# A change to a kernel

A Trainium2 kernel in raw Bass. Each change is traced through the code before it is run; then its result is given, and at the end why.

## The inputs

From the reference program:

~~~python
D_MODEL = 1024
BATCH = 1
SEQ = 256
DEPTH = 1
N_META = 16
CONV_CH = D_MODEL
CONV_WIDTH = 31
RET_HEADS = 4
RET_DK = 256
RET_DV = 512
RET_CHUNK = 128
ROPE_BASE = 10000.0
COLS_CONV = 2 * CONV_CH
COLS_Q = RET_HEADS * RET_DK
COLS_K = RET_HEADS * RET_DK
COLS_V = RET_HEADS * RET_DV
COLS_G = RET_HEADS * RET_DV
COLS_GATE = 2 * D_MODEL
PROJ_COLS = COLS_CONV + COLS_Q + COLS_K + COLS_V + COLS_G + COLS_GATE
N_EXPERTS = 32
TOP_K = 4
D_EXPERT = D_MODEL
SWIGLU_LIMIT = 7.0
SWIGLU_ALPHA = 1.702
EXPERT_BLOCK = 128
EPS = 1e-5
kernel_name = "hybrid_conv_retention_moe_block"
_drawn_inputs = setup_inputs
def setup_inputs(seed: int = 0) -> dict:
    key = jax.random.key(seed)
    ks = jax.random.split(key, 24)
    f32 = jnp.float32
    nrm = lambda k, shape, scale: jax.random.normal(k, shape, f32) * scale
    gain = lambda k, shape: 1.0 + 0.02 * jax.random.normal(k, shape, f32)
    return {
        "x": jax.random.normal(ks[0], (BATCH, SEQ, D_MODEL), f32),
        "meta_tokens": nrm(ks[1], (N_META, D_MODEL), 1.0),
        "norm_mix_w": gain(ks[2], (DEPTH, D_MODEL)),
        "w_in": nrm(ks[3], (DEPTH, D_MODEL, PROJ_COLS), D_MODEL ** -0.5),
        "conv_dw_w": nrm(ks[4], (DEPTH, CONV_WIDTH, CONV_CH), CONV_WIDTH ** -0.5),
        "conv_dw_b": nrm(ks[5], (DEPTH, CONV_CH), 0.02),
        "conv_ln_w": gain(ks[6], (DEPTH, CONV_CH)),
        "conv_ln_b": nrm(ks[7], (DEPTH, CONV_CH), 0.02),
        "w_conv_out": nrm(ks[8], (DEPTH, CONV_CH, D_MODEL), CONV_CH ** -0.5),
        "b_conv_out": nrm(ks[9], (DEPTH, D_MODEL), 0.02),
        "ret_gn_w": gain(ks[10], (DEPTH, RET_HEADS * RET_DV)),
        "w_ret_out": nrm(ks[11], (DEPTH, RET_HEADS * RET_DV, D_MODEL), (RET_HEADS * RET_DV) ** -0.5),
        "w_mix_out": nrm(ks[12], (DEPTH, D_MODEL, D_MODEL), D_MODEL ** -0.5),
        "norm_ffn_w": gain(ks[13], (DEPTH, D_MODEL)),
        "w_router": nrm(ks[14], (DEPTH, D_MODEL, N_EXPERTS), D_MODEL ** -0.5),
        "b_router": nrm(ks[15], (DEPTH, N_EXPERTS), 0.01),
        "w_gate_up": nrm(ks[16], (DEPTH, N_EXPERTS, D_MODEL, 2 * D_EXPERT), D_MODEL ** -0.5),
        "b_gate_up": nrm(ks[17], (DEPTH, N_EXPERTS, 2 * D_EXPERT), 0.02),
        "w_down": nrm(ks[18], (DEPTH, N_EXPERTS, D_EXPERT, D_MODEL), D_EXPERT ** -0.5),
        "b_down": nrm(ks[19], (DEPTH, N_EXPERTS, D_MODEL), 0.02),
        "norm_final_w": gain(ks[20], (D_MODEL,)),
    }
def setup_inputs(seed=0):
    import zlib
    import numpy as np
    out = dict(_drawn_inputs(seed))
    spreads = {}
    factors = {'b_gate_up': 5.497, 'b_down': 6.367, 'norm_final_w': 2.958}
    for name, (base, spread) in spreads.items():
        noise = np.random.default_rng([zlib.crc32(name.encode()), seed]).standard_normal(out[name].shape)
        drawn = base * np.exp(spread * noise) if base else spread * noise
        out[name] = __import__('jax').numpy.asarray(drawn.astype(out[name].dtype))
    for name, factor in factors.items():
        out[name] = (out[name] * factor).astype(out[name].dtype)
    return out
~~~

## The kernel

This version passes the check below. Parts that the changes do not touch are left out, as marked.

~~~python
from contextlib import ExitStack
import concourse.bass as bass
from concourse import mybir
F32 = mybir.dt.float32
I32 = mybir.dt.int32
U32 = mybir.dt.uint32
R32 = mybir.dt.float32r
BF16 = mybir.dt.bfloat16
ALU = mybir.AluOpType
ACT = mybir.ActivationFunctionType
AX_X = mybir.AxisListType.X
P = 128
D = 1024
KC = D // P
META = 16
REAL = 256
TT = REAL // P
TALL = META + REAL
TAPS = 31
PADL = TAPS - 1 - META
HEADS = 4
DK = 256
DV = 512
VC = DV // P
UNIT = 256
HID = 512
NE = 32
TOPK = 4
SLOTS = 64
MAXB = 48
LOADS = 12
AHEAD = 4
PLACES = 16
FIXED = 28
HW = KC * UNIT // 2
HS = 4
PARTS = 3
EPS = 1e-5
LIMIT = 7.0
ALPHA = 1.702
TAP0, LNW, LNB, BCO, GNW = 0, 256, 264, 272, 280
NPAR = 296
class Chain:
    def __init__(self, eng, sem):
        self.eng, self.sem, self.base, self.n = eng, sem, 0, 0
    def did(self, ins):
        ins.then_inc(self.sem, 1)
        self.n += 1
    def wait(self, back=0):
        self.eng.wait_ge(self.sem, self.base + (self.n - back))
    def enter(self, i, per):
        self.start, self.per = self.base + self.n, per
        self.base, self.n = i * per + self.start, 0
    def leave(self, trips):
        assert self.n == self.per, (self.n, self.per)
        self.base, self.n = self.start + trips * self.per, 0
def build_block(nc, a, out):
    with ExitStack() as ctx:
        def sb(name, shape, dt=F32):
            return ctx.enter_context(nc.sbuf_tensor(name, shape, dt))
        def sem(name):
            return ctx.enter_context(nc.semaphore(name))
        pb = ctx.enter_context(nc.psum_tensor("pb", [P, 8, 512], F32))
        n_parts, n_rt, n_scratch = 2 * KC * TALL, 5 * VC * REAL, 11296
        late_w = sb("late_w", [P, n_parts + n_rt])
# ... lines 66 to 75 left out
        bias3 = sb("bias3", [P, 3 * D], BF16)
        pick_e = sb("pick_e", [P, SLOTS], BF16)
        eid = sb("eid", [P, SLOTS])
        par = sb("par", [P, NPAR])
        ident = sb("ident", [P, P])
        ones = sb("ones", [P, P])
        before = sb("before", [P, P])
# ... lines 83 to 102 left out
        def pair_of(rows, n):
            views = [parts[0:rows, pair_at[0] + c * n:pair_at[0] + (c + 1) * n] for c in range(2)]
            pair_at[0] += 2 * n
            return views
        nhi, nlo = (v.rearrange("p (k n) -> p k n", k=KC) for v in pair_of(P, KC * TALL))
        gslot = stat[:, 21:22]
        xT = ubuf[:, 0:512].rearrange("p (k n) -> p k n", k=KC)
        actT = ubuf[:, 512:1024].rearrange("p (s c n) -> p s c n", s=2, c=4)
# ... lines 111 to 113 left out
        at = [0]
        def tmp(*shape):
            n = 1
            for s in shape:
                n *= s
            v = flat[:, at[0]:at[0] + n]
            at[0] += n
            assert at[0] <= n_scratch
            if len(shape) == 2:
                v = v.rearrange("p (a b) -> p a b", a=shape[0])
            return v
# ... lines 125 to 152 left out
        gatehot = flat[:, 0:TT * SLOTS].rearrange("p (a b) -> p a b", a=TT)
# ... lines 154 to 156 left out
        gates = flat[:, 1792:1792 + REAL]
        pick = flat[:, 2048:3072]
        act = pick[0:SLOTS, :].rearrange("p (s n) -> p s n", s=2)
        at[0] = 3072
# ... lines 161 to 201 left out
        w_used = sem("w_used")
        lgt_read = sem("lgt_read")
        hid_done = sem("hid_done")
        min_rdy, clip_rdy, sig_rdy, prod_rdy, act_rdy = (
            sem(n) for n in ("min_rdy", "clip_rdy", "sig_rdy", "prod_rdy", "act_rdy"))
        turned, at_rdy = sem("turned"), sem("at_rdy")
        down_done, y_rdy, scat_done = sem("down_done"), sem("y_rdy"), sem("scat_done")
        ght_done, gslot_rdy, hotT_rdy = sem("ght_done"), sem("gslot_rdy"), sem("hotT_rdy")
        hot_rdy, gathered, xt_rdy = sem("hot_rdy"), sem("gathered"), sem("xt_rdy")
        gh_rdy, sel_rdy, sel_used, slot_step = sem("gh_rdy"), sem("sel_rdy"), sem("sel_used"), sem("slot_step")
# ... lines 212 to 217 left out
        w_gu, w_dn = a["w_gate_up"], a["w_down"]
        def expert_src(e, of, i):
            if isinstance(e, int):
                return of[e, i, :, :]
            return of[bass.ds(e, 1), i, :, :].rearrange("o p n -> p (o n)")
        UC = D // UNIT
        U_A, U_B = 0, UC
        U_Q, U_K, U_V, U_G, U_GA, U_GB = 2 * UC, 3 * UC, 4 * UC, 6 * UC, 8 * UC, 9 * UC
        GATE0 = 2 * UC + 6 * HEADS
        RET0, CONV0 = GATE0 + 2 * UC, GATE0 + 3 * UC
        LRET, LCONV, LMIX = RET0, RET0 + 2 * UC, RET0 + 3 * UC
        def place(u):
            s = (u + 4) % 6
            return s, sum(1 for v in range(u + 1) if (v + 4) % 6 == s)
        def bank_sems(f):
            return (b_full, b_free) if f % 2 else (a_full, a_free)
        def m_raw(u, c):
            s = place(u)[0]
            return ring[:, s, :, :].rearrange("p a b -> p (a b)")[:, c * HW:(c + 1) * HW]
        def place_at(n, count=1):
            if n < 4:
                return split_w[:, n * 2 * D:(n + count) * 2 * D]
            if n < 8:
                return late_w[:, (n - 4) * 2 * D:(n - 4 + count) * 2 * D]
            first = n_scratch - 4 * D + (n - 8) * 2 * D
            return work[:, first:first + count * 2 * D]
        block = ctx.enter_context(nc.Block())
        @block.sync
        def _(sp):
            def load(u, src, col):
                s = place(u)[0]
                if u >= 6:
                    before_ = u - 6
                    if before_ < RET0:
                        sp.wait_ge(m_lo, 2 * before_ + 2)
                    elif before_ < LMIX:
                        f = RET0 + (before_ - LRET) // 2 if before_ < LCONV else CONV0 + before_ - LCONV
                        sp.wait_ge(bank_sems(f)[0], 2 * (f // 2) + 2)
                sp.dma_start(ring[:, s, :, :], src[:, :, col * UNIT:col * UNIT + UNIT]).then_inc(landed[s], 16)
            def four(i, e):
                b = (i - 1) // 3
                of, q, d = ((w_gu, 0, 0), (w_gu, 1, 0), (w_dn, 0, 0))[i % 3] if i else (w_gu, 0, 0)
                x = e + (b + 1 if i % 3 == 0 else b) if i else 0
                sp.dma_start(place_at(4 * (i % 4), 4), expert_src(x, of, q)).then_inc(e_in[i % 4], 16)
            def used(i):
                b = (i - 1) // 3
                return LOADS * b + (14, 8, 16)[i % 3] if i else AHEAD
            def later_pair(n, e, of, i):
                sp.dma_start(place_at(AHEAD + n, 2), expert_src(e, of, i // 4)[:, i % 4 * 2 * D:(i % 4 + 2) * 2 * D]).then_inc(l_in[n // 2], 16)
            xr = a["x"][0].rearrange("(t p) n -> p t n", p=P)
            sp.dma_start(hm[0:META, :], a["meta_tokens"]).then_inc(meta_in, 16)
            sp.dma_start(hx[:, 0, :], xr[:, 0, :]).then_inc(x_in, 16)
            sp.dma_start(wmb, a["norm_mix_w"][0:1, :].to_broadcast([P, D])).then_inc(wmb_in, 16)
# ... lines 271 to 312 left out
            trips = (fours - 5) // 12
            sp.wait_ge(w_used, used(0))
            four(4, 0)
            with sp.Fori(0, trips) as g:
                for i in range(5, 17):
                    sp.wait_ge(w_used, 4 * LOADS * g + used(i - 4))
                    four(i, 4 * g)
            for i in range(5 + 12 * trips, fours):
                sp.wait_ge(w_used, used(i - 4))
                four(i, 0)
            sp.wait_ge(table_done, 4)
            rounds = sp.value_load(nblocks[0:1, 0:1], min_val=NE - 1 - FIXED, max_val=MAXB - 2 - FIXED)
            last = sp.value_load(nblocks[0:1, 1:2], min_val=NE - 1, max_val=MAXB - 2)
            def reload(b, n, e, of, j):
                sp.wait_ge(w_used, LOADS * b + (AHEAD + (FIXED - 1) * LOADS + max(n + 2, 12 if n == 8 else 0)))
                later_pair(n, e, of, j)
            with sp.Fori(0, rounds) as b:
                e0 = sp.value_load(table[0:1, bass.ds(b + (FIXED + 1), 1)], min_val=0, max_val=NE - 1)
                e1 = sp.value_load(table[0:1, bass.ds(b + (FIXED + 2), 1)], min_val=0, max_val=NE - 1)
                reload(b, 0, e0, w_gu, 4)
                reload(b, 2, e0, w_gu, 6)
                reload(b, 4, e0, w_dn, 0)
                reload(b, 6, e1, w_gu, 0)
                reload(b, 8, e1, w_gu, 2)
                reload(b, 10, e0, w_dn, 2)
            el = sp.value_load(table[0:1, bass.ds(last + 1, 1)], min_val=0, max_val=NE - 1)
            reload(rounds, 0, el, w_gu, 4)
            reload(rounds, 2, el, w_gu, 6)
            reload(rounds, 4, el, w_dn, 0)
            reload(rounds, 6, el, w_dn, 2)
# ... lines 343 to 348 left out
        def _(pool):
            pool.memset(ident[:, :], 0.0).then_inc(consts, 1)
            pool.memset(ones[:, :], 1.0).then_inc(consts, 1)
            pool.memset(before[:, :], 1.0).then_inc(consts, 1)
# ... lines 353 to 358 left out
            pool.iota(iota_s[:, :], [[1, SLOTS]], base=1, channel_multiplier=0,
                      allow_small_or_imprecise_dtypes=True).then_inc(consts, 1)
            pool.iota(iota_e[:, :], [[1, NE]], base=0, channel_multiplier=0,
                      allow_small_or_imprecise_dtypes=True).then_inc(consts, 1)
            pool.iota(iota_b[:, :], [[1, MAXB]], base=0, channel_multiplier=0,
                      allow_small_or_imprecise_dtypes=True).then_inc(consts, 1)
            pool.memset(upad[:, :, 0:PADL], 0.0).then_inc(consts, 1)
            pool.memset(sg[:, :, :], 0.0).then_inc(consts, 1)
            pool.memset(yn[:, :, :], 0.0).then_inc(yn_done, 1)
            pool.memset(stat[:, 18:20], 0.0).then_inc(rope_done, 1)
            def rsqrt(o, v, n):
                return pool.tensor_tensor(o, v, mhalf[0:v.shape[0], 0:1].to_broadcast([v.shape[0], n]), ALU.pow)
# ... lines 371 to 387 left out
        def _(pe):
            def copyT(o, i, n):
                return pe.transpose(o, i, ident[0:n, 0:n])
# ... lines 391 to 402 left out
            def project(u, f, rhs):
                s, use = place(u)
                full, free = bank_sems(f)
                pe.wait_ge(landed[s], 16 * use)
                pe.wait_ge(free, 2 * (f // 2 + 1))
                for j in range(2):
                    for k in range(KC):
                        ins = pe.matmul(pb[:, 2 * (f % 2) + j, 0:REAL], ring[:, s, k, j * P:(j + 1) * P], rhs[:, k, :],
                                        start=(k == 0), stop=(k == KC - 1))
                    ins.then_inc(full, 1)
# ... lines 413 to 433 left out
            def turn_y(h1):
                pe.wait_ge(yn_done, 2 * h1 - 1)
                for c in range(VC):
                    for t in range(TT):
                        ins = copyT(pb[:, 4 + 3 * (c // 2), (c % 2) * REAL + t * P:(c % 2) * REAL + (t + 1) * P],
                                    yn[:, t, c * P:(c + 1) * P], P)
                    ins.then_inc(yt_done, 1)
# ... lines 441 to 481 left out
            def channel_sum(bank, src, done):
                for k in range(KC):
                    ins = pe.matmul(pb[:, bank, 0:REAL], ones[:, :], src[:, k, :], start=(k == 0), stop=(k == KC - 1))
                ins.then_inc(done, 1)
# ... lines 486 to 511 left out
            def turn_h2(t, half):
                pe.wait_ge(hw_done, 2 * t + half + 1)
                for k in range(4 * half, 4 * half + 4):
                    ins = copyT(pb[:, 4 + 2 * t + half, (k % 4) * P:(k % 4 + 1) * P], hw[:, t, k * P:(k + 1) * P], P)
                ins.then_inc(x2t, 1)
            def router(t, half):
                pe.wait_ge(x2e, 2 * t + half + 1)
                for k in range(4 * half, 4 * half + 4):
                    ins = pe.matmul(pb[:, 4, t * NE:(t + 1) * NE], xn2T[:, k, t * P:(t + 1) * P], wr[:, k, :],
                                    start=(k == 0), stop=(k == KC - 1))
                if half:
                    ins.then_inc(lgt, 1)
            def gather_first(t, bank):
                pe.wait_ge(xf_rdy, t + 1)
                pe.wait_ge(hot_rdy, t + 1)
                for k in range(KC):
                    ins = pe.matmul(pb[:, bank, k * SLOTS:(k + 1) * SLOTS], hw[:, t, k * P:(k + 1) * P], hot1[:, t, :],
                                    start=True, stop=True)
                return ins
            pe.wait_ge(a_free, 50)
            for t in range(TT):
                if t:
                    pe.wait_ge(b_free, 50)
                for n in range(UC):
                    s, use = place(LMIX + n)
                    pe.wait_ge(landed[s], 16 * use)
                    for k in range(KC):
                        if t == 0 and n == 0 and k in (0, KC - 2):
                            pe.wait_ge(merged, KC if k else KC - 2)
                        ins = pe.matmul(pb[:, 2 * t + n // 2, n % 2 * UNIT:(n % 2 + 1) * UNIT], yret[:, k, t * P:(t + 1) * P],
                                        ring[:, s, k, :], start=(k == 0), stop=(k == KC - 1))
# ... lines 543 to 551 left out
            pe.wait_ge(h2_done, 2)
            pe.matmul(pb[:, 0, 0:NE], before[:, :], mask[:, 0, :], start=True, stop=True).then_inc(rank_done, 1)
            for half in range(2):
                turn_h2(1, half)
# ... lines 556 to 560 left out
            pe.wait_ge(route, 2)
            pe.matmul(pb[:, 1, 0:NE], before[:, :], mask[:, 1, :], start=False, stop=True).then_inc(rank_done, 1)
            gather_first(1, 7).then_inc(gathered, 1)
            pe.matmul(pb[:, 0, NE:2 * NE], ones[:, :], mask[:, 0, :], start=True, stop=False)
            pe.matmul(pb[:, 0, NE:2 * NE], ones[:, :], mask[:, 1, :], start=False, stop=True).then_inc(rank_done, 1)
            def gather():
                for k in range(KC):
                    for n in range(PARTS * TT):
                        ins = pe.matmul(pb[:, 7, k * SLOTS:(k + 1) * SLOTS], x3[:, n % PARTS, n // PARTS, k * P:(k + 1) * P],
                                        onehot[:, n // PARTS, :], start=(n == 0), stop=(n == PARTS * TT - 1))
                ins.then_inc(gathered, 1)
            def fixed_unit(g, j):
                def at(n):
                    which, part = {0: (0, n), 1: (2, n - 6) if n > 5 else (1, n - 4), 2: (1, n - 8) if n > 9 else (2, n - 6)}[n // 4]
                    i = 3 * j + 1 + which
                    pe.wait_ge(e_in[i % 4], 48 * g + 16 * (i // 4 + 1))
                    return place_at(4 * (i % 4) + part)
                return at
            def later_unit(i):
                def at(n):
                    pe.wait_ge(l_in[n // 2], 16 * i + 16)
                    return place_at(AHEAD + n)
                return at
            def first_unit(n):
                pe.wait_ge(e_in[0], 16)
                return place_at(n)
            def hidden(s, at, n0, n=None):
                bank = 4 + s
                if n is not None:
                    pe.wait_ge(min_rdy, n)
                    pe.wait_ge(clip_rdy, n)
                for u in range(2):
                    pe.matmul(pb[u * SLOTS:(u + 1) * SLOTS, bank, :], pick_e[:, :],
                              bias3[:, u * D + s * HID:u * D + (s + 1) * HID],
                              start=True, stop=False, skip_group_check=True)
                for i in range(4):
                    w = at(n0 + i).rearrange("p (k n) -> p k n", k=2)
                    for k in range(2):
                        for u in range(2):
                            ins = pe.matmul(pb[u * SLOTS:(u + 1) * SLOTS, bank, :], xT[:, 2 * i + k, :],
                                            w[:, k, u * HID:(u + 1) * HID], start=False,
                                            stop=(i == 3 and k == 1), skip_group_check=True)
                    ins.then_inc(w_used, 1)
            def turn_act(s, n):
                pe.wait_ge(act_rdy, n)
                for c in range(4):
                    o, i = pb[:, 7, c * SLOTS:(c + 1) * SLOTS], act[:, s, c * P:(c + 1) * P]
                    if c:
                        ins = pe.transpose(o, i, ident[0:SLOTS, 0:SLOTS])
                    else:
                        pe.matmul(o, i, ident[0:SLOTS, 0:SLOTS], start=True, stop=True)
                ins.then_inc(turned, 1)
            def down(s, at, n0):
                for i in range(2):
                    w = at(n0 + i).rearrange("p (k n) -> p k n", k=2)
                    for k in range(2):
                        for c in range(2):
                            ins = pe.matmul(pb[c * SLOTS:(c + 1) * SLOTS, 6, :], actT[:, s, 2 * i + k, :],
                                            w[:, k, c * HID:(c + 1) * HID], start=False,
                                            stop=(s == 1 and i == 1 and k == 1), skip_group_check=True)
                    ins.then_inc(w_used, 1)
                return ins
            def down_bias():
                for c in range(2):
                    ins = pe.matmul(pb[c * SLOTS:(c + 1) * SLOTS, 6, :], pick_e[:, :],
                                    bias3[:, 2 * D + c * HID:2 * D + (c + 1) * HID],
                                    start=True, stop=False, skip_group_check=True)
                ins.then_inc(sel_used, 1)
            def turn_gates():
                for t in range(TT):
                    for c in range(2):
                        ins = pe.matmul(pb[c * SLOTS:(c + 1) * SLOTS, 7, t * P:(t + 1) * P], gatehot[:, t, :], ident[:, :],
                                        start=True, stop=True, skip_group_check=True)
                ins.then_inc(ght_done, 1)
            def scatter(stop):
                for t in range(TT):
                    for c in range(2):
                        rows = slice(c * SLOTS, (c + 1) * SLOTS)
                        ins = pe.matmul(pb[:, 2 * t + c, :], hotT[rows, t * P:(t + 1) * P], ysb[rows, :],
                                        start=False, stop=stop, skip_group_check=True)
                return ins
            pe.wait_ge(b3_step, 6)
            pe.wait_ge(zeroed, 1)
            pe.wait_ge(xt_rdy, 1)
            pe.wait_ge(sel_rdy, 1)
            hidden(0, first_unit, 0)
            pe.wait_ge(table_done, 4)
            pe.wait_ge(h2_done, 4)
            for t in range(TT):
                for c in range(2):
                    pe.matmul(pb[:, 2 * t + c, :], ident[:, :], hx[:, t, c * 512:(c + 1) * 512],
                              start=True, stop=False, skip_group_check=True)
            pe.wait_ge(x3_rdy, PARTS + 1)
            rounds = pe.value_load(nblocks[0:1, 0:1], min_val=NE - 1 - FIXED, max_val=MAXB - 2 - FIXED)
            last = pe.value_load(nblocks[0:1, 1:2], min_val=NE - 1, max_val=MAXB - 2)
            def first_half(b, at, more):
                hidden(1, at, 0, 2 * b + 1)
                if more:
                    pe.wait_ge(hot_rdy, 2 * b + 4)
                    gather()
                pe.wait_ge(hotT_rdy, b + 1)
                pe.wait_ge(y_rdy, b + 1)
                scatter(False).then_inc(scat_done, 1)
                if more:
                    pe.wait_ge(xt_rdy, b + 2)
                turn_act(0, 2 * b + 1)
                down_bias()
                pe.wait_ge(at_rdy, 2 * b + 1)
                down(0, at, 4)
                pe.wait_ge(gh_rdy, 2 * b + 2)
                turn_gates()
            def second_half(b, at, n0):
                pe.wait_ge(gslot_rdy, b + 1)
                turn_act(1, 2 * b + 2)
                pe.wait_ge(at_rdy, 2 * b + 2)
                down(1, at, n0)
            def whole(b, at):
                first_half(b, at, True)
                pe.wait_ge(sel_rdy, b + 2)
                hidden(0, at, 6, 2 * b + 2)
                second_half(b, at, 10)
            with pe.Fori(0, FIXED // 4) as g:
                for j in range(4):
                    whole(4 * g + j, fixed_unit(g, j))
            with pe.Fori(0, rounds) as i:
                whole(i + FIXED, later_unit(i))
            first_half(last, later_unit(rounds), False)
            second_half(last, later_unit(rounds), 6)
            pe.wait_ge(hotT_rdy, last + 2)
            pe.wait_ge(y_rdy, last + 2)
            scatter(True).then_inc(acc_done, 1)
        @block.scalar
        def _(sc):
            rows = {0: a["conv_dw_w"][0].rearrange("w (c p) -> (w c) p", p=P)}
# ... lines 695 to 700 left out
            for t in range(3):
# ... lines 702 to 708 left out
                sc.activation(junk1[0:rows_, :], hm[0:META, :] if t == 2 else hx[:, t, :], ACT.Square,
                              accum_out=stat[0:rows_, t:t + 1]).then_inc(sq_done, 1)
            for q in range(3):
                sc.dma_start(brows[q * NE:(q + 1) * NE, 0:2 * D], a["b_gate_up"][0]).then_inc(bias_in, 16)
# ... lines 713 to 717 left out
            def bias_part(rows):
                sc.activation(bias3[rows, :], brows[rows, :], ACT.Copy).then_inc(b3_step, 1)
            def high(u, c):
                s, use = place(u)
                if c == 0:
                    sc.wait_ge(landed[s], 16 * use)
                if u >= 2:
                    if c == 0:
                        sc.wait_ge(m_used, u - 1)
                    else:
                        sc.wait_ge(bank_sems(u)[0], 2 * (u // 2))
                sc.activation(whi[:, 2 * (u % 2) + c, :], m_raw(u, c), ACT.Copy).then_inc(m_hi, 1)
            for u in range(2):
                for c in range(2):
                    high(u, c)
            sc.wait_ge(cols, 3)
            sc.activation(par[:, 0:P], pb[:, 0, 0:P], ACT.Copy).then_inc(a_free, 1)
            sc.activation(par[:, P:NPAR], pb[:, 0, P:NPAR], ACT.Copy).then_inc(a_free, 1)
            for t in range(3):
                sc.wait_ge(cols, 4 + t)
# ... lines 738 to 740 left out
                else:
                    src = pb[:, 1, 0:KC * META].rearrange("p (k n) -> p k n", n=META)
                    dst = nhi[:, :, 0:META]
                sc.activation(dst, src, ACT.Copy).then_inc(colse, 1)
            sc.wait_ge(bias_in, 16 * 6)
            bias_part(slice(0, 3 * NE))
# ... lines 747 to 817 left out
            sc.wait_ge(h2_done, 2)
            sc.activation(junk2, hx[:, 0, :], ACT.Square, accum_out=stat[:, 0:1]).then_inc(sq_done, 1)
            def evacuate(t, half):
                sc.wait_ge(x2t, 2 * t + half + 1)
                sc.activation(xn2T[:, 4 * half:4 * half + 4, t * P:(t + 1) * P],
                              pb[:, 4 + 2 * t + half, :].rearrange("p (k n) -> p k n", n=P), ACT.Copy).then_inc(x2e, 1)
            def square_half(half):
                sc.wait_ge(h2_done, 3 + half)
                sc.wait_ge(sq_done, 4 + half)
                sc.activation(junk2[:, 0:512], hx[:, 1, half * 512:(half + 1) * 512], ACT.Square,
                              accum_out=stat[:, 2 - half:3 - half]).then_inc(sq_done, 1)
            def normalize(t):
                sc.wait_ge(pow_done, 4 + t)
                sc.wait_ge(x2t, 2 * t + 2)
                sc.activation(hw[:, t, :], hw[:, t, :], ACT.Copy, scale=stat[:, 6 + t:7 + t]).then_inc(xf_rdy, 1)
            def first_part(t):
                sc.wait_ge(xf_rdy, t + 1)
                sc.activation(x3[:, 0, t, :], hw[:, t, :], ACT.Copy).then_inc(x3_rdy, 1)
            evacuate(0, 0)
            evacuate(0, 1)
# ... lines 838 to 845 left out
            for t in range(TT):
                sc.wait_ge(shift_done, t + 1)
                sc.activation(gate4[:, t, :], gate4[:, t, :], ACT.Exp, accum_out=stat[:, 10 + t:11 + t]).then_inc(exp_done, 1)
            for q in range(1, PARTS):
                sc.wait_ge(xr_rdy, q)
                sc.activation(x3[:, q, :, :], hw[:, :, :], ACT.Copy).then_inc(x3_rdy, 1)
            sc.wait_ge(table_done, 4)
            last = sc.value_load(nblocks[0:1, 1:2], min_val=NE - 1, max_val=MAXB - 2)
            def sigmoid(n):
                sc.wait_ge(min_rdy, n + 1)
                sc.activation(sig, hg, ACT.Sigmoid, scale=ALPHA).then_inc(sig_rdy, 1)
            def act_turned(s, n):
                sc.wait_ge(turned, n)
                sc.activation(actT[:, s, :, :], pb[:, 7, 0:4 * SLOTS].rearrange("p (c n) -> p c n", n=SLOTS),
                              ACT.Copy).then_inc(at_rdy, 1)
            def slot_gates(b):
                sc.wait_ge(ght_done, b + 1)
                sc.wait_ge(hotT_rdy, b + 1)
                sc.activation(gates, pb[:, 7, 0:REAL], ACT.Copy, accum_out=gslot).then_inc(gslot_rdy, 1)
            def weigh(b, used):
                sc.wait_ge(w_used, used)
                sc.wait_ge(scat_done, b + 1)
                sc.wait_ge(gslot_rdy, b + 1)
                sc.activation(ysb, pb[:, 6, :], ACT.Copy, scale=gslot).then_inc(y_rdy, 1)
            sigmoid(1)
            with sc.Fori(0, last) as b:
                sc.activation(stat[:, 20:21], mhalf[:, :], ACT.Sigmoid)
                sigmoid(2 * b + 2)
                act_turned(0, 2 * b + 1)
                slot_gates(b)
                act_turned(1, 2 * b + 2)
                sigmoid(2 * b + 3)
                weigh(b, LOADS * b + 16)
            sigmoid(2 * last + 2)
            act_turned(0, 2 * last + 1)
            slot_gates(last)
            act_turned(1, 2 * last + 2)
            weigh(last, LOADS * last + 12)
            sc.wait_ge(acc_done, 1)
            for t in range(TT):
                if t:
                    sc.wait_ge(sq_done, 6 + t)
                sc.activation(junk2, pb[:, 2 * t:2 * t + 2, :].rearrange("p a b -> p (a b)"), ACT.Square,
                              accum_out=stat[:, t:t + 1]).then_inc(sq_done, 1)
        @block.vector
        def _(dve):
            def variance(t, rows, n):
                dve.wait_ge(sq_done, n)
                dve.tensor_scalar(stat[0:rows, 3 + t:4 + t], stat[0:rows, t:t + 1], 1.0 / D, EPS, ALU.mult,
                                  ALU.add).then_inc(vr_done, 1)
            dve.memset(bias3[3 * NE:P, :], 0.0).then_inc(zeroed, 1)
            for c in (22, 23):
                dve.memset(stat[:, c:c + 1], 0.0).then_inc(b_free, 1)
# ... lines 899 to 907 left out
            def low(u, c):
                dve.wait_ge(m_hi, 2 * u + c + 1)
                dve.tensor_tensor(wlo[:, 2 * (u % 2) + c, :], m_raw(u, c), whi[:, 2 * (u % 2) + c, :].bitcast(F32),
                                  ALU.subtract).then_inc(m_lo, 1)
# ... lines 912 to 924 left out
            dve.wait_ge(b3_step, 1)
            dve.tensor_tensor(brows, brows, bias3[0:3 * NE, :], ALU.subtract).then_inc(b3_step, 1)
            dve.wait_ge(consts, 9)
            taps = par[:, 0:256].rearrange("p (w c) -> p w c", c=KC)
            gn = Chain(dve, gn_step)
            rope = Chain(dve, rope_step)
            def gated_input(i):
                for j in range(2):
                    dve.wait_ge(b_full, 2 * i + (1 + j))
                    dve.wait_ge(a_free, 2 * i + (3 + j))
                    dve.tensor_tensor(upad[:, 2 * i + j, PADL:PADL + TALL], pb[:, 2 + j, 0:TALL],
                                      sigb[:, j, :], ALU.mult).then_inc(b_free, 1)
# ... lines 937 to 964 left out
            def gate_y(h):
                h1 = h + 2
                dve.wait_ge(a_free, 6 * h1 + 4)
                dve.wait_ge(b_free, 6 * h1 + 4)
                for c in range(VC):
                    dve.wait_ge(yt_done, 4 * h1 - (2 if c < 2 else 0))
                    w = par[:, GNW + h * VC + c:GNW + h * VC + c + 1]
                    dve.scalar_tensor_tensor(out=rT[:, (h + 1) * VC + c, :],
                                             in0=pb[:, 4 + 3 * (c // 2), (c % 2) * REAL:(c % 2 + 1) * REAL], scalar=w,
                                             in1=sg[:, c, :], op0=ALU.mult, op1=ALU.mult).then_inc(rt_done, 1)
            def decayed(h):
                dve.wait_ge(sc_done, 3 * h + 2)
                dve.tensor_tensor(sA, pb[:, 7, 0:REAL], decay[:, h, 0:REAL], ALU.mult).then_inc(s_done, 1)
                dve.tensor_tensor(sM[0:META, :], pb[0:META, 7, REAL:2 * REAL],
                                  decay[0:META, h, META:TALL], ALU.mult).then_inc(s_done, 1)
            def decayed_late(h):
                dve.wait_ge(sc_done, 3 * h + 3)
                dve.tensor_tensor(sB, pb[:, 4, 0:P], decay[:, h, 0:P], ALU.mult).then_inc(s_done, 1)
# ... lines 983 to 997 left out
            def group_norm(h):
                dve.wait_ge(gp_done, h + 1)
                for t in range(TT):
                    dve.tensor_scalar(yn[:, t, :], pb[:, 5 + t, :], bmv[:, t, 0:1], stat[:, 18 + t:19 + t],
                                      ALU.subtract, ALU.mult).then_inc(yn_done, 1)
# ... lines 1003 to 1075 left out
            def gated_ret(r):
                f = RET0 + r
                full, free = bank_sems(f)
                dve.wait_ge(b_free, 2 * GATE0 // 2 + 2 * r + 4)
                for j in range(2):
                    dve.wait_ge(full, 2 * (f // 2) + 1 + j)
                    dve.tensor_tensor(yret[:, 2 * r + j, :], pb[:, 2 * (f % 2) + j, 0:REAL], sgb[:, 2 * r + j, :],
                                      ALU.mult).then_inc(free, 1)
# ... lines 1084 to 1118 left out
            def residual(t, half):
                part = slice(half * 512, (half + 1) * 512)
                dve.wait_ge(mix_done, 4 * t + 2 * half + 2)
                dve.tensor_tensor(hx[:, t, part], hx[:, t, part], pb[:, 2 * t + half, :], ALU.add).then_inc(h2_done, 1)
                dve.wait_ge(nwb_in, 32)
                dve.wait_ge(h2_done, 2 * t + half + 1)
                dve.tensor_tensor(hw[:, t, part], hx[:, t, part], nwb[:, 0, part], ALU.mult).then_inc(hw_done, 1)
            rt = Chain(dve, route_step)
            def do(ins):
                rt.did(ins)
                rt.wait()
# ... lines 1130 to 1144 left out
            def settle(t):
                dve.wait_ge(rank_done, t + 1)
                do(dve.scalar_tensor_tensor(out=slot[:, t, :], in0=pb[:, t, 0:NE], scalar=1.0, in1=mask[:, t, :],
                                            op0=ALU.add, op1=ALU.mult))
                dve.tensor_scalar(hot1[:, t, :], iota_s[:, :], slot[:, t, 0:1], None, ALU.is_equal).then_inc(hot_rdy, 1)
            def shift(t):
                dve.tensor_scalar(gate4[:, t, :], top[:, t, 0:TOPK], top[:, t, 0:1], None,
                                  ALU.subtract).then_inc(shift_done, 1)
# ... lines 1153 to 1195 left out
            def pick_rows(b):
                col = tabf[:, b:b + 1] if isinstance(b, int) else tabf[:, bass.ds(b, 1)]
                dve.tensor_scalar(pick_e[:, :], eid[:, :], col, None, ALU.is_equal).then_inc(sel_rdy, 1)
            def tokens(n):
                dve.wait_ge(gathered, n)
                dve.tensor_copy(xT, pb[:, 7, :].rearrange("p (k n) -> p k n", n=SLOTS)).then_inc(xt_rdy, 1)
# ... lines 1202 to 1228 left out
            def gate_rows(n, e):
                first = isinstance(e, int)
                for t in range(TT):
                    dve.tensor_scalar(gatehot[:, t, :], iota_s[:, :], slot[:, t, e:e + 1] if first else slotc[:, t:t + 1],
                                      gdense[:, t, e:e + 1] if first else gdense[:, t, bass.ds(e, 1)],
                                      ALU.is_equal, ALU.mult).then_inc(gh_rdy, 1)
                dve.wait_ge(gh_rdy, 2 * n + 2)
            def next_rows(n, e):
                if isinstance(e, int):
                    here, ahead = slot[:, :, e:e + 1], off[:, n:n + 1]
                else:
                    here, ahead = slot[:, :, bass.ds(e, 1)], off[:, bass.ds(n, 1)]
                dve.tensor_scalar(slotc[:, :].rearrange("p (t o) -> p t o", o=1), here, ahead, None,
                                  ALU.subtract).then_inc(slot_step, 1)
                dve.wait_ge(slot_step, n)
                for t in range(TT):
                    dve.tensor_scalar(onehot[:, t, :], iota_s[:, :], slotc[:, t:t + 1], None,
                                      ALU.is_equal).then_inc(hot_rdy, 1)
            def activate(s, n, used):
                dve.wait_ge(w_used, used)
                if not isinstance(n, int):
                    dve.wait_ge(act_rdy, n - 1)
                dve.tensor_scalar(hg, pb[0:SLOTS, 4 + s, :], LIMIT, None, ALU.min).then_inc(min_rdy, 1)
                dve.tensor_scalar(hu, pb[SLOTS:P, 4 + s, :], -LIMIT, LIMIT, ALU.max, ALU.min).then_inc(clip_rdy, 1)
                dve.wait_ge(sig_rdy, n)
                dve.tensor_tensor(sig, sig, hg, ALU.mult).then_inc(prod_rdy, 1)
                dve.wait_ge(clip_rdy, n + 1)
                dve.wait_ge(prod_rdy, n)
                dve.scalar_tensor_tensor(out=act[:, s, :], in0=hu, scalar=1.0, in1=sig, op0=ALU.add,
                                         op1=ALU.mult).then_inc(act_rdy, 1)
            def slots_hot(b):
                dve.wait_ge(gslot_rdy, b + 1)
                dve.tensor_scalar(hotT, gates, 0.0, None, ALU.is_gt).then_inc(hotT_rdy, 1)
            gate_rows(0, 0)
            next_rows(1, 1)
            activate(0, 1, 4)
            with dve.Fori(0, last) as b:
# ... lines 1266 to 1268 left out
                tokens(b + 2)
                dve.wait_ge(sel_used, b + 1)
                pick_rows(b + 1)
                slots_hot(b)
                gate_rows(b + 1, e1)
                next_rows(b + 2, e2)
                activate(0, 2 * b + 3, LOADS * b + 14)
            activate(1, 2 * last + 2, LOADS * last + 8)
            slots_hot(last)
            for t in range(TT):
                variance(t, P, 7 + t)
            for t in range(TT):
                dve.wait_ge(pow_done, 6 + t)
# ... lines 1282 to 1284 left out
NAMES = ["x", "meta_tokens", "norm_mix_w", "w_in", "conv_dw_w", "conv_dw_b", "conv_ln_w", "conv_ln_b", "w_conv_out",
         "b_conv_out", "ret_gn_w", "w_ret_out", "w_mix_out", "norm_ffn_w", "w_router", "b_router", "w_gate_up",
         "b_gate_up", "w_down", "b_down", "norm_final_w"]
def shape_tables():
    import numpy as np
    f = np.float32
    inv = (f(10000.0) ** (-np.arange(0, DK, 2, dtype=f) / f(DK))).astype(f)
    ang = (inv[:, None] * np.arange(TALL, dtype=f)[None, :]).astype(f)
    lg = np.log1p(-np.exp2(-5.0 - np.arange(HEADS)))
    n = np.arange(TALL)[None, :] - np.arange(P)[:, None]
    dec = np.where(n[:, None, :] >= 0, np.exp(lg[None, :, None] * np.maximum(n, 0)[:, None, :]), 0.0) * DK ** -0.5
    rows = np.arange(P)
    eid = np.where(rows < 3 * NE, rows % NE, -1).astype(f)[:, None].repeat(SLOTS, 1)
    return {"eid": np.ascontiguousarray(eid), "cos": np.cos(ang).astype(f), "sin": np.sin(ang).astype(f), "decay": np.ascontiguousarray(dec.astype(f))}
def expert_units(w_gate_up, w_down):
    gu = w_gate_up[0].reshape(NE, 8, P, 2, 2, HID).transpose(0, 4, 2, 1, 3, 5).reshape(NE, 2, P, 8 * D)
    dn = w_down[0].reshape(NE, 8, P, D).transpose(0, 2, 1, 3).reshape(NE, 1, P, 8 * D)
    return {"w_gate_up": gu, "w_down": dn}
def kernel(**inputs):
# ... lines 1304 to 1310 left out
    for name in dict.fromkeys(NAMES + list(tables)):
        arr = np.ascontiguousarray(tables[name] if name in tables else inputs[name])
        arrays[f"in_{name}"] = arr
        aps[name] = nc.dram_tensor(f"in_{name}", arr.shape, mybir.dt.from_np(arr.dtype), kind="ExternalInput").ap()
    out = nc.dram_tensor("out_0", (1, REAL, D), F32, kind="ExternalOutput").ap()
# ... lines 1316 to 1318 left out
~~~

## The check

Each version is built for the chip and then run in the instruction-level simulator with its race detector on. The run must end, and the outputs must be finite and agree with the reference within bounds. A version can fail by a data race, a semaphore race, a deadlock, NaN or inf, wrong values, a read of memory that it has not written, or a refusal by the build. The simulator fills memory that was never written with NaN and refuses most reads of bytes that still belong to an earlier tile.

## Change 1, to the kernel above

~~~diff
--- before.py
+++ after.py
@@ -256,12 +256,11 @@
                 sp.dma_start(ring[:, s, :, :], src[:, :, col * UNIT:col * UNIT + UNIT]).then_inc(landed[s], 16)
             def four(i, e):
                 b = (i - 1) // 3
-                of, q, d = ((w_gu, 0, 0), (w_gu, 1, 0), (w_dn, 0, 0))[i % 3] if i else (w_gu, 0, 0)
-                x = e + (b + 1 if i % 3 == 0 else b) if i else 0
+                of, q = ((w_dn, 0), (w_gu, 1), (w_gu, 0))[i % 3] if i else (w_gu, 0)
+                x = e + (b + 1 if i % 3 == 2 else b) if i else 0
                 sp.dma_start(place_at(4 * (i % 4), 4), expert_src(x, of, q)).then_inc(e_in[i % 4], 16)
             def used(i):
-                b = (i - 1) // 3
-                return LOADS * b + (14, 8, 16)[i % 3] if i else AHEAD
+                return 4 * i + 4
             def later_pair(n, e, of, i):
                 sp.dma_start(place_at(AHEAD + n, 2), expert_src(e, of, i // 4)[:, i % 4 * 2 * D:(i % 4 + 2) * 2 * D]).then_inc(l_in[n // 2], 16)
             xr = a["x"][0].rearrange("(t p) n -> p t n", p=P)
@@ -324,16 +323,16 @@
             rounds = sp.value_load(nblocks[0:1, 0:1], min_val=NE - 1 - FIXED, max_val=MAXB - 2 - FIXED)
             last = sp.value_load(nblocks[0:1, 1:2], min_val=NE - 1, max_val=MAXB - 2)
             def reload(b, n, e, of, j):
-                sp.wait_ge(w_used, LOADS * b + (AHEAD + (FIXED - 1) * LOADS + max(n + 2, 12 if n == 8 else 0)))
+                sp.wait_ge(w_used, LOADS * b + (FIXED * LOADS - 3 * AHEAD + n + 2))
                 later_pair(n, e, of, j)
             with sp.Fori(0, rounds) as b:
                 e0 = sp.value_load(table[0:1, bass.ds(b + (FIXED + 1), 1)], min_val=0, max_val=NE - 1)
                 e1 = sp.value_load(table[0:1, bass.ds(b + (FIXED + 2), 1)], min_val=0, max_val=NE - 1)
                 reload(b, 0, e0, w_gu, 4)
                 reload(b, 2, e0, w_gu, 6)
-                reload(b, 4, e0, w_dn, 0)
-                reload(b, 6, e1, w_gu, 0)
-                reload(b, 8, e1, w_gu, 2)
+                reload(b, 4, e1, w_gu, 0)
+                reload(b, 6, e1, w_gu, 2)
+                reload(b, 8, e0, w_dn, 0)
                 reload(b, 10, e0, w_dn, 2)
             el = sp.value_load(table[0:1, bass.ds(last + 1, 1)], min_val=0, max_val=NE - 1)
             reload(rounds, 0, el, w_gu, 4)
@@ -571,8 +570,7 @@
                 ins.then_inc(gathered, 1)
             def fixed_unit(g, j):
                 def at(n):
-                    which, part = {0: (0, n), 1: (2, n - 6) if n > 5 else (1, n - 4), 2: (1, n - 8) if n > 9 else (2, n - 6)}[n // 4]
-                    i = 3 * j + 1 + which
+                    i, part = 3 * j + 1 + n // 4, n % 4
                     pe.wait_ge(e_in[i % 4], 48 * g + 16 * (i // 4 + 1))
                     return place_at(4 * (i % 4) + part)
                 return at
@@ -584,23 +582,28 @@
             def first_unit(n):
                 pe.wait_ge(e_in[0], 16)
                 return place_at(n)
-            def hidden(s, at, n0, n=None):
+            def hidden(s, at, n0, sel, n=None, tokens=None):
                 bank = 4 + s
                 if n is not None:
                     pe.wait_ge(min_rdy, n)
                     pe.wait_ge(clip_rdy, n)
-                for u in range(2):
-                    pe.matmul(pb[u * SLOTS:(u + 1) * SLOTS, bank, :], pick_e[:, :],
-                              bias3[:, u * D + s * HID:u * D + (s + 1) * HID],
-                              start=True, stop=False, skip_group_check=True)
+                if tokens is not None:
+                    pe.wait_ge(xt_rdy, tokens)
                 for i in range(4):
                     w = at(n0 + i).rearrange("p (k n) -> p k n", k=2)
                     for k in range(2):
                         for u in range(2):
                             ins = pe.matmul(pb[u * SLOTS:(u + 1) * SLOTS, bank, :], xT[:, 2 * i + k, :],
-                                            w[:, k, u * HID:(u + 1) * HID], start=False,
-                                            stop=(i == 3 and k == 1), skip_group_check=True)
-                    ins.then_inc(w_used, 1)
+                                            w[:, k, u * HID:(u + 1) * HID], start=(i == 0 and k == 0),
+                                            stop=False, skip_group_check=True)
+                    if i < 3:
+                        ins.then_inc(w_used, 1)
+                pe.wait_ge(sel_rdy, sel)
+                for u in range(2):
+                    ins = pe.matmul(pb[u * SLOTS:(u + 1) * SLOTS, bank, :], pick_e[:, :],
+                                    bias3[:, u * D + s * HID:u * D + (s + 1) * HID],
+                                    start=False, stop=True, skip_group_check=True)
+                ins.then_inc(w_used, 1)
             def turn_act(s, n):
                 pe.wait_ge(act_rdy, n)
                 for c in range(4):
@@ -610,16 +613,14 @@
                     else:
                         pe.matmul(o, i, ident[0:SLOTS, 0:SLOTS], start=True, stop=True)
                 ins.then_inc(turned, 1)
-            def down(s, at, n0):
-                for i in range(2):
-                    w = at(n0 + i).rearrange("p (k n) -> p k n", k=2)
-                    for k in range(2):
-                        for c in range(2):
-                            ins = pe.matmul(pb[c * SLOTS:(c + 1) * SLOTS, 6, :], actT[:, s, 2 * i + k, :],
-                                            w[:, k, c * HID:(c + 1) * HID], start=False,
-                                            stop=(s == 1 and i == 1 and k == 1), skip_group_check=True)
-                    ins.then_inc(w_used, 1)
-                return ins
+            def down(s, at, n0, i):
+                w = at(n0 + i).rearrange("p (k n) -> p k n", k=2)
+                for k in range(2):
+                    for c in range(2):
+                        ins = pe.matmul(pb[c * SLOTS:(c + 1) * SLOTS, 6, :], actT[:, s, 2 * i + k, :],
+                                        w[:, k, c * HID:(c + 1) * HID], start=False,
+                                        stop=(s == 1 and i == 1 and k == 1), skip_group_check=True)
+                ins.then_inc(w_used, 1)
             def down_bias():
                 for c in range(2):
                     ins = pe.matmul(pb[c * SLOTS:(c + 1) * SLOTS, 6, :], pick_e[:, :],
@@ -629,7 +630,7 @@
             def turn_gates():
                 for t in range(TT):
                     for c in range(2):
-                        ins = pe.matmul(pb[c * SLOTS:(c + 1) * SLOTS, 7, t * P:(t + 1) * P], gatehot[:, t, :], ident[:, :],
+                        ins = pe.matmul(pb[c * SLOTS:(c + 1) * SLOTS, 4, t * P:(t + 1) * P], gatehot[:, t, :], ident[:, :],
                                         start=True, stop=True, skip_group_check=True)
                 ins.then_inc(ght_done, 1)
             def scatter(stop):
@@ -641,9 +642,7 @@
                 return ins
             pe.wait_ge(b3_step, 6)
             pe.wait_ge(zeroed, 1)
-            pe.wait_ge(xt_rdy, 1)
-            pe.wait_ge(sel_rdy, 1)
-            hidden(0, first_unit, 0)
+            hidden(0, first_unit, 0, 1, tokens=1)
             pe.wait_ge(table_done, 4)
             pe.wait_ge(h2_done, 4)
             for t in range(TT):
@@ -654,38 +653,41 @@
             rounds = pe.value_load(nblocks[0:1, 0:1], min_val=NE - 1 - FIXED, max_val=MAXB - 2 - FIXED)
             last = pe.value_load(nblocks[0:1, 1:2], min_val=NE - 1, max_val=MAXB - 2)
             def first_half(b, at, more):
-                hidden(1, at, 0, 2 * b + 1)
+                hidden(1, at, 0, b + 1, 2 * b + 1)
                 if more:
                     pe.wait_ge(hot_rdy, 2 * b + 4)
                     gather()
                 pe.wait_ge(hotT_rdy, b + 1)
                 pe.wait_ge(y_rdy, b + 1)
                 scatter(False).then_inc(scat_done, 1)
+                pe.wait_ge(min_rdy, 2 * b + 2)
+                pe.wait_ge(clip_rdy, 2 * b + 2)
+                pe.wait_ge(gh_rdy, 2 * b + 2)
+                turn_gates()
                 if more:
                     pe.wait_ge(xt_rdy, b + 2)
                 turn_act(0, 2 * b + 1)
                 down_bias()
+            def second_half(b, at, n0):
                 pe.wait_ge(at_rdy, 2 * b + 1)
-                down(0, at, 4)
-                pe.wait_ge(gh_rdy, 2 * b + 2)
-                turn_gates()
-            def second_half(b, at, n0):
-                pe.wait_ge(gslot_rdy, b + 1)
+                down(0, at, n0, 0)
                 turn_act(1, 2 * b + 2)
+                down(0, at, n0, 1)
                 pe.wait_ge(at_rdy, 2 * b + 2)
-                down(1, at, n0)
+                down(1, at, n0 + 2, 0)
+                down(1, at, n0 + 2, 1)
             def whole(b, at):
                 first_half(b, at, True)
-                pe.wait_ge(sel_rdy, b + 2)
-                hidden(0, at, 6, 2 * b + 2)
-                second_half(b, at, 10)
+                pe.wait_ge(gslot_rdy, b + 1)
+                hidden(0, at, 4, b + 2, 2 * b + 2)
+                second_half(b, at, 8)
             with pe.Fori(0, FIXED // 4) as g:
                 for j in range(4):
                     whole(4 * g + j, fixed_unit(g, j))
             with pe.Fori(0, rounds) as i:
                 whole(i + FIXED, later_unit(i))
             first_half(last, later_unit(rounds), False)
-            second_half(last, later_unit(rounds), 6)
+            second_half(last, later_unit(rounds), 4)
             pe.wait_ge(hotT_rdy, last + 2)
             pe.wait_ge(y_rdy, last + 2)
             scatter(True).then_inc(acc_done, 1)
@@ -861,7 +863,7 @@
             def slot_gates(b):
                 sc.wait_ge(ght_done, b + 1)
                 sc.wait_ge(hotT_rdy, b + 1)
-                sc.activation(gates, pb[:, 7, 0:REAL], ACT.Copy, accum_out=gslot).then_inc(gslot_rdy, 1)
+                sc.activation(gates, pb[:, 4, 0:REAL], ACT.Copy, accum_out=gslot).then_inc(gslot_rdy, 1)
             def weigh(b, used):
                 sc.wait_ge(w_used, used)
                 sc.wait_ge(scat_done, b + 1)
@@ -871,14 +873,14 @@
             with sc.Fori(0, last) as b:
                 sc.activation(stat[:, 20:21], mhalf[:, :], ACT.Sigmoid)
                 sigmoid(2 * b + 2)
+                slot_gates(b)
                 act_turned(0, 2 * b + 1)
-                slot_gates(b)
                 act_turned(1, 2 * b + 2)
                 sigmoid(2 * b + 3)
                 weigh(b, LOADS * b + 16)
             sigmoid(2 * last + 2)
+            slot_gates(last)
             act_turned(0, 2 * last + 1)
-            slot_gates(last)
             act_turned(1, 2 * last + 2)
             weigh(last, LOADS * last + 12)
             sc.wait_ge(acc_done, 1)
@@ -1272,7 +1274,7 @@
                 slots_hot(b)
                 gate_rows(b + 1, e1)
                 next_rows(b + 2, e2)
-                activate(0, 2 * b + 3, LOADS * b + 14)
+                activate(0, 2 * b + 3, LOADS * b + 12)
             activate(1, 2 * last + 2, LOADS * last + 8)
             slots_hot(last)
             for t in range(TT):
~~~

### Trace

1. The hunks in order.
 - `four`/`used`: the fixed unit order becomes gate_up half 1, next gate_up half 0, down. Touches `e_in` and `w_used`.
 - `reload`: new `w_used` threshold and new pair order. Touches `l_in` and places 4 to 15.
 - `fixed_unit`: index `i = 3j+1+n//4`.
 - `hidden`: bias matmul moved last, with waits on `xt_rdy` and `sel_rdy` inside; banks 4 and 5.
 - `down`: split into single loads; bank 6.
 - `turn_gates`: bank 7 becomes bank 4. `first_half`, `second_half` and `whole` are reordered.
 - Scalar: `slot_gates` reads bank 4 and runs before `act_turned(0)`.
 - Vector: the `activate(0)` threshold goes from +14 to +12.

2. Counts of `w_used`. The first `hidden(0)` gives three increments for i<3 and one after the bias, so 4. Block b then adds 4 in `hidden(1)`, 4 in `hidden(0)` and 4 in four `down` calls. It therefore starts at 12b+4 and reaches 12b+8, 12b+12 and 12b+16. `activate(1)` at 12b+8 (visible for the last block), `activate(0, ..., LOADS * b + 12)` and `weigh` at 12b+16 match. The last weigh, at 12·last+12, matches 4+4 after the start value.

3. Fixed units. i=1 is gate_up 1 of expert 0, i=2 gate_up 0 of expert 1, i=3 down of expert 0, and i=4 gate_up 1 of expert 1 (b=1). `whole` reads n=0..3 as i=3j+1, n=4..7 as 3j+2 and n=8..11 as 3j+3, in the same order. Unit i is finished at 4i+4, which is `used(i)`, and `four(i)` waits for `used(i-4)`, the previous holder of place 4(i%4). With g, 12 units add 48 to `w_used` and 48 to each `e_in`. This part closes. The lines computing `fours` are left out; the last fixed unit that PE reads is i=84.

4. Bank 4 in `turn_gates`. Does the new write meet `activate(0)` still reading bank 4? `activate` waits `clip_rdy, n + 1` after its own clip, so these counters run one ahead. `pe.wait_ge(min_rdy, 2 * b + 2)` and the matching clip wait therefore name `activate(0, 2b+1)`, the bank's reader. The next `hidden(0)` follows `pe.wait_ge(gslot_rdy, b + 1)`, incremented by the scalar read of bank 4. Both directions are ordered.

5. PSUM flags in `hidden`. With `start=(i == 0 and k == 0)` for each u, partitions 0-63 and 64-127 are separate quadrants, so by the Trainium skill's PSUM page one start does not clear the other's bits. The bias adds with start=False over the same columns. In `turn_gates` nothing accumulates, so the second t clearing bits is harmless. Operands are the same kinds as before.

6. Can the new order deadlock? PE in block b: hidden(1), gather, scatter, turn_gates, turn_act(0), down_bias, then the `gslot_rdy` wait. Scalar runs sigmoid(2b+2), fed by `activate(1)` once hidden(1) is done, then `slot_gates`, which needs `ght_done` (already issued by PE) and `hotT_rdy` b+1 (already required by PE's scatter). `gh_rdy` 2b+2 comes from `gate_rows` of the previous trip. `sel_rdy` b+2 needs `sel_used` b+1 from `down_bias`, which precedes it. No cycle appears.

7. Buffer reuse after the reorder.
 - `hotT`: rewritten after `gslot_rdy` b+1, which follows turn_gates, now issued after scatter; matmuls complete in program order per the Trainium skill's TensorE page.
 - `gatehot`: rewritten after the same `gslot_rdy`.
 - `act[:, 0]`: rewritten after `w_used` 12b+12, later than turn_act(0).
 - Bank 7: turn_act(1) follows `at_rdy` 2b+1, and the next gather follows `at_rdy` 2b+2.
 - `pick_e`: rewritten after `sel_used`, which follows hidden(1).
 
 These close.

8. First later trip, b=0. The threshold is 336-12+n+2 = 326+n. Places 4-7 were held by i=81 (finished at 328), places 8-11 by i=82 (332) and places 12-15 by i=83 (336). n=0 needs 326, n=4 needs 330 and n=10 needs 336. All are exact.

9. Second later trip, b=1. Is 338+n late enough? `later_pair` writes `place_at(AHEAD + n, 2)` again, so places 4 and 5 now hold pair n=0 of block 28, written in trip 0. Block 28 starts at `w_used` 12·28+4 = 340 and finishes its loads 0 and 1 at 342. The new wait for n=0 is 12+326 = 338. At 338 PE is still in the `down` calls of block 27, which end at 340. The removed threshold gave 12 + 4 + 324 + 2 = 342, exactly the needed value. The new one is 4 short.

10. Does another wait save it? SP's earlier waits are 336 at most, and `value_load` of the table orders nothing with PE. PE's only guard is `pe.wait_ge(l_in[n // 2], 16 * i + 16)`, which is 16 for block 28 and can be met by trip 0's load. The second DMA therefore writes places 4 and 5 with no ordering against PE's reads of them in block 28's `hidden(1)`. Nor has SP waited, even through PE, for the first DMA into those places, so the two writes are also unordered. `rounds` is at least NE-1-FIXED = 3, so trip 1 always runs.

11. The same shortfall for other n and trips. Trip b needs 12(27+b)+4+n+2 = 330+12b+n and waits for 326+12b+n, for every n and for the final `reload(rounds, ...)`. Pairs are overwritten up to four loads before they are consumed. The contents and order of the later pairs (gate_up 1, next gate_up 0, down) match `later_unit`; only the release is early.

12. Side effect on `l_in`. Two DMAs in flight may share `l_in[0]`, and the wait at 16 could then be met by a mix of increments; the Trainium skill's DMA page warns of this shared-semaphore case. It follows from the same missing order. Wrong weights would be a further consequence.

13. Weighing. The fixed phase, the bank 4 move and the scalar reorder close. The missing order in the later phase is present on every schedule: weight places are rewritten by DMA without ordering against the PE read. The forecast is a data race on the weight places at the second later trip; a semaphore race on `l_in` is the nearest alternative.

Verdict before the run: it fails with a data race (chance of passing: 4 in 100).

### Result

The version failed with a data race.

~~~text
RaceCondition: Single-core race (core 0)
WRITE(late_w) without proper synchronization with prior op READ(late_w) which is PE instruction #5732, but this WRITE is only synchronized with PE instructions through #5723. The current op is SDMA packets on HWDGE queue of SP (qSPDynamicHW) engines 0,1,2,3,4,5,6,7,8,9,10,11,12,13,14,15 (#155 on engine 0).
Prior Instruction I-2614 :  PE Matmult wait:S[l_in0]>=R[PE_tmp_2611] out=[dt.float32@pb_set+2560:[[4096, 64], [1, 512]]] in=[dt.float32@late_w_set:[[9472, 128], [1, 512]], dt.float32@ubuf_set:[[2288, 128], [1, 64]]] start_tensor_calc=True stop_tensor_calc=False tile_size=(128, 64) tile_position=(0, 0) 
Current Instruction I-381 :  SP DMACopy out=[dt.float32@late_w_set:[[9472, 128], [1, 4096]], R64[SP_bcreg0_lo:SP_bcreg0_hi]] in=[dt.float32@in_w_gate_up_set:R[SP_tmp_379][[8192, 128], [1, 4096]], R64[SP_bcreg0_lo:SP_bcreg0_hi]] queue=qSPDynamicHW mode=Copy oob_is_err=True cce_op=AluOpType.bypass single_packet=False ant_dge_precooked=True  update:S[l_in0]+=16
~~~

## Trying a fix

Steps 9 and 11 found this: I-381 rewrites `late_w` on `l_in0`, synchronized through PE #5723 only, while I-2614 (#5732) reads it. A repair must restore the 330+12b+n release from b=1 on; the shared threshold in `reload` mends every pair and the final four calls.

~~~diff
--- before.py
+++ after.py
@@ -324,5 +324,5 @@
             last = sp.value_load(nblocks[0:1, 1:2], min_val=NE - 1, max_val=MAXB - 2)
             def reload(b, n, e, of, j):
-                sp.wait_ge(w_used, LOADS * b + (FIXED * LOADS - 3 * AHEAD + n + 2))
+                sp.wait_ge(w_used, LOADS * b + (FIXED * LOADS - 2 * AHEAD + n + 2))
                 later_pair(n, e, of, j)
             with sp.Fori(0, rounds) as b:
~~~

The base becomes 336-8+n+2, so each rewrite follows the last PE read of its pair, and each `l_in` increment follows the PE wait of the previous trip. Trip 0 now waits for at most 340, which block 27 reaches on fixed units alone, so no deadlock is expected. The remaining risk is a fault in the bank 4 move or in left-out lines, such as `fours`, that the race hid; the printed counts agree. Chance of passing: 90 in 100.

The patched version passed the check.

The run agrees with the release count for later trips and shows no second fault in the simulator; it was not run on a chip. The patch cures the fault, since PE has read the old weights before SP rewrites them. It gives up an overlap: trip 0 needs only 326+n, as step 8 counts, but waits for 330+n, as the kernel before the change did for all but n=8. The bank 4 move was not tested alone.

## Why change 1 failed

A weight place may be rewritten only after its last reader is done with it, which SP learns here from `w_used`. For trips from b=1 on, that reader is later block 27+b, which is done with pair n at 330+12b+n. The threshold of change 1 is 326+12b+n, which is exact for the fixed units of trip 0 and four counts short from b=1 on. The rule comes from the code. Before the change, `AHEAD + (FIXED - 1) * LOADS` with `max(n + 2, ...)` protected these lines. A chip could be harmed too: the Trainium skill has engines and DMA ordered only by semaphores, so block 29's weights may land under block 28's reads (not run).

The trace in hindsight. The forecast was right, by the right cause. Steps 9 and 10 decided it and hold.

Step 11 is false for the first trip: "Trip b needs 12(27+b)+4+n+2 = 330+12b+n". For b=0 the need is 326+n, because fixed units hold the places; the shortfall of 4 begins at b=1.

The sharing of `l_in` in step 12 is absent from the patched version: at 342 PE has already passed its `l_in[0]` wait for the earlier load. The result supports the closings of steps 4 to 7, since the patched version keeps those lines, for the simulator only.

To carry over. When a change rewrites a DMA reuse threshold or the order of its loads, compute the threshold for the second trip, where the loop's own loads are the readers, as well as for the first, where the previous phase's are.
